# A change to a kernel

A Trainium2 kernel in Tile. Each change is traced through the code before it is run; then its result is given, and at the end why.

## The inputs

From the reference program:

~~~python
D_MODEL = 1024
BATCH = 1
SEQ = 256
DEPTH = 2
HEAD_DIM = 64
DIL_GROUPS = ((128, 1), (512, 4), (2048, 16))
HEADS_PER_DIL_GROUP = 4
N_HEADS_A = HEADS_PER_DIL_GROUP * len(DIL_GROUPS)
N_HEADS_B = 6
N_HEADS_C = 6
N_HEADS = N_HEADS_A + N_HEADS_B + N_HEADS_C
MIX_WIDTH = N_HEADS * HEAD_DIM
WIDTH_A = HEADS_PER_DIL_GROUP * HEAD_DIM
WIDTH_B = N_HEADS_B * HEAD_DIM
WIDTH_C = N_HEADS_C * HEAD_DIM
ROPE_DIM = HEAD_DIM // 4
ROPE_THETA = 500000.0
MOBA_BLOCK = 256
MOBA_TOPK = 3
MOBA_QCHUNK = 32
SB_QBLOCK = 128
D_FF = 4 * D_MODEL
N_BRANCHES = 3
NORM_EPS = 1e-6
IN_COLS = 3 * MIX_WIDTH + N_BRANCHES * D_MODEL
GRID_W = 64
CTX_LEN = 256
MIX_WIDTH_2 = D_MODEL
GROUP_WIDTH = MIX_WIDTH_2 // 2
N_Q_HEADS = GROUP_WIDTH // HEAD_DIM
N_KV_HEADS = N_Q_HEADS // 4
KV_WIDTH = N_KV_HEADS * HEAD_DIM
HYENA_WIDTH = GROUP_WIDTH
HYENA_ORDER = 2
HYENA_SHORT_CONV = 3
HYENA_EMB = 33
HYENA_HIDDEN = 64
HYENA_DECAY_TARGET = 1e-2
HYENA_SHORT_DECAY_PCT = 0.3
Q_BLOCK = 128
def setup_inputs(seed=0):
    out = dict(first_inputs(seed))
    for name, value in second_inputs(seed + 1).items():
        if name != "x":
            out[name + "_2"] = value
    return out
def setup_inputs(seed=0):
    import zlib
    import numpy as np
    out = dict(_drawn_inputs(seed))
    spreads = {}
    factors = {'glob_q_norm_2': 8.0,
     'glob_k_norm_2': 8.0,
     'hy_conv_b_2': 2.932,
     'win_q_norm_2': 8.0,
     'win_k_norm_2': 8.0,
     'win_sink_2': 8.0,
     'nat_q_norm_2': 8.0,
     'nat_k_norm_2': 8.0,
     'nat_rpb_2': 36.111}
    for name, (base, spread) in spreads.items():
        noise = np.random.default_rng([zlib.crc32(name.encode()), seed]).standard_normal(out[name].shape)
        drawn = base * np.exp(spread * noise) if base else spread * noise
        out[name] = jnp.asarray(drawn.astype(out[name].dtype))
    for name, factor in factors.items():
        out[name] = (out[name] * factor).astype(out[name].dtype)
    return out
~~~

## The kernel

This version passes the check below. Parts that the changes do not touch are left out, as marked.

~~~python
import functools
import math
from contextlib import ExitStack
import numpy as np
import concourse.bass as bass
import concourse.tile as tile
from concourse import mybir
F32 = mybir.dt.float32
F32R = mybir.dt.float32r
AF = mybir.ActivationFunctionType
ALU = mybir.AluOpType
PSUM = bass.MemoryType.PSUM
P = 128
T = 256
D = 1024
NCH = D // P
EPS = 1e-6
NEG = -1e30
def _rope1():
    inv = np.exp(np.float32(-math.log(500000.0)) * np.arange(0, 16, 2, dtype=np.float32) / np.float32(16)).astype(np.float32)
    ang = np.arange(T, dtype=np.float32)[:, None] * inv[None, :]
    cos, sin = np.cos(ang).T.astype(np.float32), np.sin(ang).T.astype(np.float32)
    c, s = np.ones((P, T), np.float32), np.zeros((P, T), np.float32)
    for h in (0, 64):
        c[h:h + 8], c[h + 8:h + 16] = cos, cos
        s[h:h + 8], s[h + 8:h + 16] = -sin, sin
    return c, s
# ... lines 28 to 32 left out
    add = lambda m: np.where(m, 0.0, NEG).astype(np.float32)
# ... lines 34 to 39 left out
    kk = np.arange(P)
    tri = -(kk[:, None] >= kk[None, :]).astype(np.float32)
    parts = {
        "ident": np.eye(P, dtype=np.float32),
        "mean": np.full((P, P), 1.0 / D, np.float32),
        "tri": tri,
        "neg1": np.full((P, P), -1.0, np.float32),
        "ropec": rc, "ropes": rs,
# ... lines 48 to 52 left out
MAGIC = 12582912.0
SIN = [(-1.0) ** i / math.factorial(2 * i + 1) for i in range(10)]
TWO_PI = (6.28125, 0.0019353071795864769)
HYPOS = 33
SHUF8 = [i ^ 8 if i < 16 else i for i in range(32)]
QK_A = [("q", 0), ("q", 1), ("q", 2), ("q", 3), ("q", 4), ("q", 5), ("k", 0), ("k", 1), ("k", 2), ("k", 3), ("k", 4), ("k", 5)]
QK_B = [("q", 6), ("q", 7), ("k", 6), ("k", 7), ("q", 8), ("k", 8)]
QK_C = [("q", 9), ("q", 10), ("k", 9), ("k", 10), ("q", 11), ("k", 11)]
QK_ORDER = QK_A + QK_B + QK_C
GATE_ORDER = [b * 8 + 2 * i + j for i in range(4) for b in range(3) for j in range(2)]
HYPOS = 33
PERM = np.concatenate([np.arange(64) + 64 * h for p in range(4) for h in (p, p + 4)])
def _consts2():
    t = np.arange(T)
    row, col = (t // 64).astype(np.float32), (t % 64).astype(np.float32)
# ... lines 68 to 111 left out
def _fm_tiles(w):
    k, f = w.shape
    return w.reshape(k // P, P, f // P, P).transpose(2, 1, 0, 3).reshape(f // P, P, k)
def _tm_tiles(w, n, m=2):
    f = w.shape[1]
    return w.reshape(NCH // m, m, P, f // n, n).transpose(3, 0, 2, 1, 4).reshape(f // n, NCH // m, P, m * n)
# ... lines 118 to 140 left out
    at = lambda names, sizes: dict(zip(names, np.cumsum((0,) + sizes)))
    off = at(("aq", "ak", "av", "hu", "ag", "hg"), (512, 128, 128, 1536, 512, 512))
# ... lines 143 to 145 left out
    off = at(("wq", "wk", "wv", "nq", "nk", "nv", "wg", "ng"), (512, 128, 128, 512, 512, 512, 512, 512))
# ... lines 147 to 169 left out
    row, cl = t // 64, t % 64
# ... lines 171 to 178 left out
class _K:
    NU = {"u": 36, "v": 16}
    def __init__(self, tc, ctx, ins):
        self.tc, self.nc, self.ins = tc, tc.nc, ins
        pool = lambda n, **kw: ctx.enter_context(tc.tile_pool(name=n, bufs=1, **kw))
        self.res, self.wp, self.up, self.tp = pool("res"), pool("w"), pool("u"), pool("t")
        self.ps = pool("ps", space=PSUM)
        self.log_table, self.tanhs = None, []
        self.pending, self.rate = [], 1
        self.flows, self.tail = [], None
    def psum(self, tag="mm"):
        return self.ps.tile([P, 512], F32, name="ps_" + tag, tag=tag, bufs={"mm": 3, "s": 2, "n": 1, "t": 1, "o": 1}[tag])
    def u(self, name, dtype=F32, tag="u"):
        return self.up.tile([P, 512], dtype, name=name, tag=tag, bufs=self.NU[tag])
    def pair(self, name, tag="u"):
        t = self.u(name, F32R, tag)
        return t[:, :T], t[:, T:]
    def parts(self, name):
        return self.u(name, F32R), self.u(name, F32R)
    def t2(self, name, dtype=F32, tag="q"):
        return self.tp.tile([P, 512], dtype, name=name, tag="t2" + tag, bufs={"a": 8, "q": 4, "h": 4}[tag])
    def t1(self, name, cols=T, tag="q"):
        if cols != T:
            return self.tp.tile([P, cols], F32, name=name, tag=f"t{cols}", bufs=24)
        return self.tp.tile([P, T], F32, name=name, tag="t1" + tag, bufs={"a": 2, "q": 4}[tag])
    def tmp(self, name, cols):
        return self.t1(name) if cols == T else self.t2(name)
    def load(self, src, name="c", tag="u"):
        t = self.u(name, tag=tag)
        t = t[:src.shape[0], :src.shape[1]]
        self.nc.sync.dma_start(t, src)
        return t
    def behind(self, ins, after):
        for i in after:
            self.tc.add_manual_dep(ins.ins, i.ins.name, mybir.DependencyInfo(mybir.DependencyClass.NoSync, mybir.DependencyReason.DATA),
                                   reason="order on an engine")
        return ins
    def table(self, after=(), name="natural_log_exp_and_others"):
        return self.behind(self.nc.scalar.preload_act_table_set(name), after)
    def split(self, hi, lo, v):
        self.nc.scalar.copy(hi, v)
        self.nc.vector.tensor_sub(lo, v, hi)
    def raw(self, src, n=1024, pieces=1):
        t = self.wp.tile([P, 1024], F32, name="raw", tag="raw", bufs=5)
        for i in range(pieces):
            s = slice(i * n // pieces, (i + 1) * n // pieces)
            self.nc.sync.dma_start(t[:, s], src[:, s])
        return t[:, :n]
    def weights(self, src, n=1024, pool=False, pieces=1):
        raw = self.raw(src, n, pieces)
        hi = self.wp.tile([P, 1024], F32R, name="hi", tag="hi", bufs=3)
        lo = self.wp.tile([P, 1024], F32R, name="lo", tag="lo", bufs=3)
        for i in range(pieces):
            s = slice(i * n // pieces, (i + 1) * n // pieces)
            self.nc.scalar.copy(hi[:, s], raw[:, s])
            (self.nc.gpsimd if pool else self.nc.vector).tensor_sub(lo[:, s], raw[:, s], hi[:, s])
        for _ in range(self.rate):
            if self.pending:
                self.pending.pop(0)()
        return hi, lo
    def pause(self, n=1):
        while n and self.flows:
            if next(self.flows[0], self) is self:
                self.flows.pop(0)
            else:
                n -= 1
    def drain(self, n=100):
        for flow in self.flows[:n]:
            for _ in flow:
                pass
        self.flows = self.flows[n:]
    def settle(self):
        if self.tail:
            fn, self.tail = self.tail, None
            fn()
    def stream(self, srcs, first=(), depth=1, pool=()):
        ahead = list(first)
        for i, src in enumerate(srcs):
            ahead.append(self.weights(src, pool=i in pool, pieces=2 if first and not i else 1))
            if len(ahead) > depth:
                yield ahead.pop(0)
        yield from ahead
    def mm3(self, out, w, x, start, stop):
        mm = self.nc.tensor.matmul
        (wh, wl), (xh, xl) = w, x
        mm(out, wh, xh, start=start, stop=False)
        mm(out, wh, xl, start=False, stop=False)
        mm(out, wl, xh, start=False, stop=stop)
    def fm(self, *args):
        _run(self.fmg(*args))
    def fmg(self, out, w, at, acts, start=True, stop=True):
        hi, lo = w
        n = len(acts)
        for c in range(n):
            s = slice((at + c) * P, (at + c + 1) * P)
            self.mm3(out, (hi[:, s], lo[:, s]), acts[c], start and c == 0, stop and c == n - 1)
            if c % 4 == 3:
                yield
    def tm(self, srcs, n, h, emit):
        acc = [self.psum() for _ in range(2)]
        for c2, src in enumerate(srcs):
            hi, lo = self.weights(src, 2 * n)
            for t, p in enumerate(acc):
                s = slice(t * P, (t + 1) * P)
                for c in (2 * c2, 2 * c2 + 1):
                    cs = slice((c % 2) * n, (c % 2 + 1) * n)
                    xh, xl = h[c]
                    self.mm3(p[:, :n], (xh[:, s], xl[:, s]), (hi[:, cs], lo[:, cs]), c == 0, c == NCH - 1)
                yield
        for t, p in enumerate(acc):
            emit(t, p[:, :n])
    def rsqrt(self, r, v, t):
        nc = self.nc
        self.last_ln = nc.scalar.activation(r, v, AF.Ln, bias=self.eps[:v.shape[0]])
        if self.log_table:
            self.behind(self.last_ln, [self.log_table])
        nc.scalar.activation(r, r, AF.Exp, scale=-0.5)
        nc.vector.scalar_tensor_tensor(t, v, EPS, r, op0=ALU.add, op1=ALU.mult)
        nc.vector.scalar_tensor_tensor(t, t, -0.5, r, op0=ALU.mult, op1=ALU.mult)
        nc.vector.scalar_tensor_tensor(r, t, 1.5, r, op0=ALU.add, op1=ALU.mult)
    def acc(self):
        return _Squares(self)
    def rstd(self, acc):
        p = self.psum("n")
        acc.mean(p[:, :T])
        r = self.tp.tile([P, T], F32, name="rstd", tag="rstd", bufs=3)
        self.rsqrt(r, p[:, :T], self.t1("nt"))
        return r
    def sigmoids(self, pairs):
        nc = self.nc
        with self.tc.issue_after(self.last_exp.ins):
            done = [nc.scalar.activation(out, x, AF.Sigmoid) for out, x in pairs]
        self.table(done)
    def exp(self, *args, **kw):
        self.last_exp = self.nc.scalar.activation(*args, **kw)
    def exp_rows(self, sb, mn, scale, src=None):
        ls = self.t1("ls", 1)
        self.exp(sb, sb if src is None else src, AF.Exp, scale=scale, bias=mn, accum_out=ls)
        return ls
class _Squares:
    def __init__(self, k):
        self.k, self.sum = k, k.tp.tile([P, T], F32, name="acc", tag="acc", bufs=2)
    def add(self, c, x, g=1.0):
        nc = self.k.nc
        if c == 0:
            nc.scalar.activation(self.sum, x, AF.Square, scale=g)
            return
        sq = self.k.tp.tile([P, T], F32, name="sq", tag="sq", bufs=2)
        nc.scalar.activation(sq, x, AF.Square, scale=g)
        if c == NCH - 1:
            self.last = sq
        else:
            nc.gpsimd.tensor_add(self.sum, self.sum, sq)
    def mean(self, p):
        for i, a in enumerate((self.sum, self.last)):
            self.k.nc.tensor.matmul(p, self.k.mean, a, start=i == 0, stop=i == 1)
    def mean_tok(self, p, t):
        for i, a in enumerate((self.sum, self.last)):
            self.k.nc.tensor.matmul(p, a[:, t * P:(t + 1) * P], self.k.mean[:, :2], start=i == 0, stop=i == 1)
def _run(pieces):
    for _ in pieces:
        pass
def _flow(parts):
    tail = None
    for part in parts:
        while True:
            try:
                next(part)
            except StopIteration as e:
                if tail:
                    tail()
                tail = e.value
                break
            if tail:
                tail()
                tail = None
            yield
    if tail:
        tail()
def _cut(parts, i):
    return tuple(t[:, i * T:(i + 1) * T] for t in parts)
def _bc(ap, n):
    return ap[:, None, :].to_broadcast([P, n, ap.shape[-1]])
def _v3(t):
    return t.rearrange("p (a b) -> p a b", b=T)
def _half(half):
    return slice(half * 64, half * 64 + 64)
WARM = 13
DEPTH = 2
POOL = (4, 7, 10)
PP = [((), ()), ((1,), ()), ((), (1,)), (1,), (), (), ()]
PA = [1, 1, 2, 1, 3, 1]
PB = [1, 2, 1, 2, 1]
def block1(k, x, first, layers=(0, 1), fill=None):
    nc, ins = k.nc, k.ins
    g1 = k.g1
    def gx(c, gi):
        g = g1[:, gi * 8 + c:gi * 8 + c + 1]
        hi, lo = k.pair("h")
        nc.scalar.activation(hi, x[c], AF.Copy, scale=g)
        nc.vector.scalar_tensor_tensor(lo, x[c], g, hi, op0=ALU.mult, op1=ALU.subtract)
        return hi, lo
    h = []
    for c in range(NCH):
        if c % 2 == 0 and k.start:
            k.start.pop(0)()
        h.append(gx(c, 2 * layers[0]))
    acc = None
    for l in layers:
        rstd = rtok = None
        qkt, vt, oT = {}, {}, []
        ct = [k.load(ins["c1"][:, 256 + 512 * i:768 + 512 * i], "c1") for i in range(5)]
        rope_ = ct[0]
        maska = (ct[1][:, :384], (ct[2], ct[3][:, :T]))
        maskb = (ct[1][:, 384:], (ct[3][:, T:],))
        maskc, tri = ct[4][:, :384], ct[4][:, 384:]
        def rstd_tok():
            p = k.psum("n")
            for t in range(2):
                acc.mean_tok(p[:, 2 * t:2 * t + 2], t)
            r = k.t1("rtok", 4)
            k.rsqrt(r, p[:, :4], k.t1("ntok", 4))
            return r
        late = []
        def qk_block(b, rope):
            nonlocal acc
            p = k.psum()
            for f in range(2):
                yield from k.fmg(p[:, f * T:(f + 1) * T], next(wqk), 0, h)
            if acc is None:
                acc = k.acc()
                for c in range(NCH):
                    acc.add(c, x[c])
            def post():
                out = k.u("qk")
                if rope:
                    t, sh = k.t2("qs"), k.t2("sh")
                    nc.vector.stream_shuffle(sh, p, SHUF8)
                    nc.vector.tensor_tensor(_v3(t), _v3(p), _bc(rope_[:, :T], 2), op=ALU.mult)
                    nc.vector.tensor_tensor(_v3(sh), _v3(sh), _bc(rope_[:, T:], 2), op=ALU.mult)
                    nc.vector.tensor_add(out, t, sh)
                else:
                    nc.vector.tensor_tensor(_v3(out), _v3(p), _bc(rstd, 2), op=ALU.mult)
                for f in range(2):
                    qkt[QK_ORDER[2 * b + f]] = out[:, f * T:(f + 1) * T]
            if b > 1:
                post()
                return
            late.append(post)
            def posts():
                nonlocal rstd, rtok
                rstd, rtok = k.rstd(acc), rstd_tok()
                nc.vector.tensor_tensor(_v3(rope_), _v3(rope_), _bc(rstd, 2), op=ALU.mult)
                late[0]()
                k.pending.insert(0, late[1])
            return posts if b else None
        def v_group(n):
            def emit(t, p):
                v = k.u("v")[:, :384]
                nc.scalar.activation(v, p, AF.Copy, scale=rtok[:, 2 * t:2 * t + 1])
                vt[n, t] = v
            yield from k.tm([ins["wv"][l, n, i] for i in range(4)], 384, h, emit)
        def pv(o, heads, pT, start, stop):
            for t in range(2):
                for half in range(2):
                    n, off = divmod(heads[half], 6)
                    out, p = (o[_half(half), P * t:T], pT[half][:, T * t:T * t + T - P * t])
                    nc.tensor.matmul(out, vt[n, t][:, off * 64:off * 64 + 64], p, start=start and t == 0, stop=stop and t == 1)
        def softmax_pair(hs, masks):
            ng = len(hs[0])
            prob = []
            for qt in range(2):
                nk = (qt + 1) * P
                sbs = [[k.t2("sb", tag="a")] + ([k.t1("sb", tag="a")] if ng * nk > 512 else []) for _ in range(2)]
                prev = [1e30, 1e30]
                per = 512 // nk
                for i, g in enumerate(range(0, ng, per)):
                    n = min(ng - g, per)
                    sp = [k.psum("s") for _ in range(2)]
                    for j in range(n):
                        for half in range(2):
                            hd, ps = hs[half][g + j], _half(half)
                            nc.tensor.matmul(sp[half][:, j * nk:(j + 1) * nk], qkt["q", hd // 2][ps, qt * P:(qt + 1) * P],
                                             qkt["k", hd // 2][ps, :nk], start=True, stop=True)
                    mask = masks[1][i] if qt else masks[0]
                    for half in range(2):
                        mn = k.t1("mn", 1)
                        nc.vector.tensor_tensor_reduce(out=sbs[half][i][:, :n * nk], in0=sp[half][:, :n * nk], in1=mask, scale=-0.125,
                                                       scalar=prev[half], op0=ALU.add, op1=ALU.min, accum_out=mn)
                        prev[half] = mn
                    if g + per < ng:
                        k.pause(PA[0])
                for half in range(2):
                    sb = [s[:, :min(512, ng * nk - 512 * i)] for i, s in enumerate(sbs[half])]
                    ls = [k.exp_rows(s, prev[half], -1.0) for s in sb]
                    if len(sb) > 1:
                        nc.vector.tensor_add(ls[0], ls[0], ls[1])
                    nc.vector.reciprocal(ls[0], ls[0])
                    for s in sb:
                        nc.vector.tensor_scalar(s, s, ls[0], None, op0=ALU.mult)
                    prob.append(sb)
                k.settle()
                k.pause(PA[1 + qt])
            o = k.psum("o")
            for g in range(ng):
                pT = []
                for half in range(2):
                    tp = k.psum("tn"[half])
                    p0, p1 = prob[half], prob[2 + half]
                    nc.tensor.transpose(tp[:, :P], p0[0][:, g * P:(g + 1) * P], k.ident)
                    nc.tensor.transpose(tp[:, P:T], p1[g // 2][:, g % 2 * T:g % 2 * T + P], k.ident)
                    nc.tensor.transpose(tp[:, T:T + P], p1[g // 2][:, g % 2 * T + P:(g % 2 + 1) * T], k.ident)
                    pT.append(k.t2("pT", tag="a"))
                    nc.scalar.copy(pT[half][:, :384], tp[:, :384])
                k.pause(PA[3])
                if g < ng - 1:
                    pv(o, [hs[half][g] for half in range(2)], pT, g == 0, False)
            def tail():
                pv(o, [hs[half][ng - 1] for half in range(2)], pT, ng == 1, True)
                output(o)
            k.tail = tail
        def stick_pair(hds):
            sps, aa, ze = [k.psum("s") for _ in range(2)], [], []
            for t in range(2):
                for half in range(2):
                    ps, hd = _half(half), hds[half]
                    q, kk = qkt["q", hd // 2][ps], qkt["k", hd // 2][ps]
                    nc.tensor.matmul(sps[half][:, t * T:(t + 1) * T - P * t], kk[:, t * P:(t + 1) * P], q[:, t * P:], start=True, stop=True)
            for half in range(2):
                z, e = (k.t2(n, tag="a")[:, :384] for n in ("z", "e"))
                nc.vector.scalar_tensor_tensor(z, sps[half][:, :384], 0.125, maskc, op0=ALU.mult, op1=ALU.add)
                nc.scalar.activation(e, z, AF.Abs)
                nc.scalar.activation(e, e, AF.Exp, scale=-1.0)
                nc.scalar.activation(e, e, AF.Ln, bias=1.0)
                nc.vector.scalar_tensor_tensor(e, z, 0.0, e, op0=ALU.max, op1=ALU.add)
                ze.append((z, e))
            k.settle()
            k.pause(PA[4])
            for half, (z, e) in enumerate(ze):
                a = k.t2("a", tag="a")[:, :384]
                lp = k.psum("tn"[half])
                nc.tensor.matmul(lp[:, :T], tri, e[:, :T], start=True, stop=False)
                nc.tensor.matmul(lp[:, P:T], k.neg1, e[:, T:T + P], start=False, stop=True)
                nc.tensor.matmul(lp[:, T:T + P], tri, e[:, T:T + P], start=True, stop=True)
                nc.vector.tensor_add(a, lp[:, :384], z)
                k.exp(a, a, AF.Exp)
                aa.append(a)
            k.pause(PA[5])
            def tail():
                o = k.psum("o")
                pv(o, hds, aa, True, True)
                output(o)
            k.tail = tail
        def output(o):
            hi, lo = k.pair("oT", "v")
            k.split(hi, lo, o[:, :T])
            oT.append((hi, lo))
        gates = {}
        def gate(b):
            p = k.psum()
            for f in range(2):
                yield from k.fmg(p[:, f * T:(f + 1) * T], k.weights(ins["wg"][l, 2 * b + f]), 0, h)
            gt = k.u("gt")
            nc.vector.tensor_tensor(_v3(gt), _v3(p), _bc(rstd, 2), op=ALU.mult)
            gates[b % 3, b // 3] = gt
        wqk = k.stream([ins["wqk"][l, i] for i in range(len(first), 12)], first, DEPTH, POOL)
        first = ()
        _run(_flow([qk_block(b, True) for b in range(6)] + [v_group(0), v_group(1)]))
        wqk = k.stream([ins["wqk"][l, i] for i in range(12, 18)])
        k.flows = [_flow([qk_block(b, True) for b in range(6, 9)] + [v_group(2)])]
        for p in range(2):
            softmax_pair([[g * 4 + 2 * p + half for g in range(3)] for half in range(2)], maska)
        k.drain()
        wqk = k.stream([ins["wqk"][l, i] for i in range(18, 24)])
        k.flows = [_flow([qk_block(b, False) for b in range(9, 12)] + [v_group(3)])]
        for p in range(6, 9):
            softmax_pair([[2 * p], [2 * p + 1]], maskb)
# ... lines 556 to 560 left out
        k.drain()
        k.sigmoids([(g, g) for _, g in sorted(gates.items(), key=lambda i: i[0][::-1])] + (fill(l, 0) if fill else []))
        mg = []
        def split_mg(m):
            for f in range(2):
                hi, lo = k.pair("mg")
                k.split(hi, lo, m[:, f * T:(f + 1) * T])
                mg.append((hi, lo))
        for b in range(4):
            ws = [k.weights(ins["wo"][l, 2 * b + f]) for f in range(2)]
            if b:
                split_mg(m)
            m = k.t2("m")
            for i, (c0, n) in enumerate(((0, 2), (2, 3), (5, 3))):
                p = k.psum(("mm", "s", "mm")[i])
                for f in range(2):
                    k.fm(p[:, f * T:(f + 1) * T], ws[f], c0, oT[c0:c0 + n])
                t = k.t2("mt") if i else m
                nc.vector.tensor_mul(t, p, gates[i, b])
                if i:
                    nc.gpsimd.tensor_add(m, m, t)
        h = []
        acc = k.acc()
        early = []
        for c in range(2):
            early.append((k.psum(), k.weights(ins["wo"][l, 8 + c])))
            k.fm(early[c][0][:, :T], early[c][1], 0, mg[:6], True, False)
        split_mg(m)
        for c in range(NCH):
            if c < 2:
                p, w = early[c]
                k.fm(p[:, :T], w, 6, mg[6:], False, True)
            else:
                p = k.psum()
# ... lines 595 to 599 left out
        for hf in range(2):
            u = []
            for b in range(8 * hf, 8 * hf + 8):
# ... lines 603 to 609 left out
                if fill:
                    fill(l, 1)
                r, uh, ul = k.t2("r"), k.u("uh", F32R, "v"), k.u("ul", F32R, "v")
                nc.scalar.activation(r, p, AF.Relu)
                nc.vector.tensor_mul(r, r, r)
                k.split(uh, ul, r)
                for f in range(2):
                    s = slice(f * T, (f + 1) * T)
                    u.append((uh[:, s], ul[:, s]))
            if hf:
                h = []
                if l == layers[-1]:
                    acc2 = k.acc()
            for c in range(NCH):
# ... lines 624 to 631 left out
                if hf:
                    if l != layers[-1]:
                        h.append(gx(c, 2 * l + 2))
                    acc.add(c, x[c])
                    if l == layers[-1]:
                        acc2.add(c, x[c], g1[:, 32 + c:33 + c])
    if fill:
# ... lines 639 to 641 left out
    if fill:
        gg = k.res.tile([P, NCH], F32, name="gg")
# ... lines 644 to 648 left out
        rr = k.tp.tile([P, T], F32, name="rstd", tag="rstd", bufs=3)
        k.rsqrt(rr, v, k.t1("nt"))
        nc.vector.tensor_mul(rr, rr, rf)
        hx = modulate(k, x, lambda c: gg[:, c:c + 1], lambda c: k.ada[:, 0, c, 0:1], rr, 2)
    def finish(after=()):
        for c in range(NCH):
            k.behind(nc.vector.scalar_tensor_tensor(x[c], x[c], g1[:, 32 + c:33 + c], rf, op0=ALU.mult, op1=ALU.mult), after)
    if fill:
        return hx, finish
    finish()
def ada(k):
    nc, ins, g2 = k.nc, k.ins, k.g2
    sc = k.res.tile([P, NCH, 2], F32, name="sc")
    e = k.res.tile([P, NCH, 2], F32, name="sce")
    b = k.res.tile([P, 2, 24], F32, name="bada")
    out = k.res.tile([P, 2, 24, 2], F32, name="adaT")
# ... lines 665 to 668 left out
    groups = [[(l, s) for s in range(4)] for l in range(2)] + [[(l, s) for l in range(2) for s in (4, 5)]]
    for i, group in enumerate(groups):
        ps = k.psum("o")
        for c in range(NCH):
            raws = [k.raw(ins["wada"][i, c, :, 1024 * n:1024 * n + 1024]) for n in range(2)]
            for g in range(4):
                nc.tensor.matmul(ps[32 * g:32 * g + 2, :], sc[:, c, :], raws[g // 2][:, 512 * (g % 2):512 * (g % 2) + 512],
                                 start=c == 0, stop=c == NCH - 1)
            if c < NCH - 1:
                yield
        rows = k.t2("rows")
        nc.gpsimd.memset(rows, 0.0)
        tp = k.psum("o")
        for g in range(4):
            r = slice(32 * g, 32 * g + 2)
            nc.scalar.copy(rows[r, :], ps[r, :])
        for j in range(4):
            nc.tensor.transpose(tp[:, j * P:(j + 1) * P], rows[:, j * P:(j + 1) * P], k.ident)
        tv = tp.rearrange("p (a b) -> p a b", b=P)
        for g, (l, s) in enumerate(group):
            nc.vector.tensor_tensor(out[:, l, 4 * s:4 * s + 4, :], tv[:, :, 32 * g:32 * g + 2],
                                    b[:, l, 4 * s:4 * s + 4, None].to_broadcast([P, 4, 2]), op=ALU.add)
# ... lines 691 to 696 left out
def hyena_spectra(k, spec):
# ... lines 698 to 728 left out
    ny = k.res.tile([P, 4], F32, name="ny")
    nyr = k.res.tile([P, 4], F32R, name="nyr")
# ... lines 731 to 787 left out
def context(k):
    nc, ins = k.nc, k.ins
    cx = []
    for c in range(0, NCH, 2):
        t = k.u("cx")
        nc.sync.dma_start(_v3(t), ins["ctx"][:, c:c + 2])
        cx += [t[:, :T], t[:, T:]]
    return cx
# ... lines 796 to 798 left out
    def chunk(c):
        hi, lo = h[c]
        t = k.t1("mt")
        nc.vector.scalar_tensor_tensor(t, xs[c], scale(c), r, op0=ALU.mult, op1=ALU.mult)
        nc.scalar.activation(hi, t, AF.Identity, bias=shift(c))
        nc.vector.scalar_tensor_tensor(lo, t, shift(c), hi, op0=ALU.add, op1=ALU.subtract)
# ... lines 805 to 812 left out
def modnorm(k, xs, l, j, rate=0):
    acc = k.acc()
    for c in range(NCH):
        acc.add(c, xs[c])
    adc = lambda which: lambda c: k.ada[:, l, 8 * which + c, j:j + 1]
    return modulate(k, xs, adc(1), adc(0), k.rstd(acc), rate)
def block2(k, x, spec):
# ... lines 820 to 823 left out
    g8 = k.res.tile([P, 22], F32, name="g8")
    nc.vector.tensor_scalar(g8, g2[:, :22], 0.125, None, op0=ALU.mult)
    nsink = k.res.tile([P, 8], F32, name="nsink")
# ... lines 827 to 829 left out
    def proj(src, b, hs, pool=()):
        ws = [k.weights(src[2 * b + f], pool=f in pool) for f in range(2)]
        out = []
        for h in hs:
            p = k.psum()
            for f in range(2):
                yield from k.fmg(p[:, f * T:(f + 1) * T], ws[f], 0, h)
            out.append(p)
        return out
# ... lines 839 to 856 left out
    def silu2(p, tanh):
        out = k.u("sg")
        k.tanhs.append(k.behind(nc.scalar.activation(out, p, AF.Tanh, scale=0.5), [tanh]))
        nc.vector.scalar_tensor_tensor(out, out, 1.0, p, op0=ALU.add, op1=ALU.mult)
        return [out[:, :T], out[:, T:]]
    def values(p, tag="u"):
        vf, out = k.t1("vf"), k.u("vt", tag=tag)
        nc.scalar.copy(vf, p)
        def later():
            tp = k.psum("n")
            for t in range(2):
                nc.tensor.transpose(tp[:, t * P:(t + 1) * P], vf[:, t * P:(t + 1) * P], k.ident)
            nc.scalar.copy(out[:, :T], tp[:, :T])
        return [out[:, :P], out[:, P:T]], later
    def attend(out, q, keys, vs, mask=None, sc=None):
        nk = sum(a[0].shape[-1] for a in keys)
        n0 = keys[0][0].shape[-1] if mask else 0
        nt = nk // P
        pT = [[k.t2("pT", tag="a") for _ in range(nt // 2)] for _ in range(2)]
# ... lines 876 to 911 left out
        for t in range(2):
            for half in range(2):
# ... lines 914 to 918 left out
                k.pause(PB[2])
        def tail():
            o = k.psum("o")
            for i in range(nt):
                for half in range(2):
                    nc.tensor.matmul(o[_half(half), :T], vs[half][i][:, :64], _v3(pT[half][i // 2])[:, i % 2, :], start=i == 0, stop=i == nt - 1)
            nc.scalar.copy(out, o[:, :T])
        k.tail = tail
    def attend_pairs(fn, out, start=0, stop=2):
        for i in range(start, stop):
            os_ = k.u("os", tag="v")
            for f in range(2):
                out.append(os_[:, f * T:(f + 1) * T])
                fn(out[-1], 2 * i + f)
    def gated(o, sg, out):
        y = k.t1("y")
        nc.vector.scalar_tensor_tensor(y, sg, 0.5, o, op0=ALU.mult, op1=ALU.mult)
        hi, lo = k.pair("y")
        k.split(hi, lo, y)
        out.append((hi, lo))
    def project_out(y, j, xx):
        for c in range(NCH):
            p = k.psum()
            k.fm(p[:, :T], k.weights(ins["wo2"][0, c]), 0, y)
            nc.vector.scalar_tensor_tensor(xx[c], p[:, :T], adc(0, 2, c, j), xx[c], op0=ALU.mult, op1=ALU.add)
    def tables():
        fw, gi = (k.u("fwh", F32R), k.u("fwl", F32R)), [(k.u("gih", F32R), k.u("gil", F32R)) for _ in range(2)]
        k.split(*fw, k.raw(ins["hfw"], 512))
        raw = k.raw(ins["hgi"])
        for i in range(2):
            k.split(*gi[i], raw[:, 512 * i:512 * i + 512])
        return fw, gi
    vs, qs, os_, kt, parts = [None, None], [[], []], [[], []], k.parts("kall"), {}
    def kv(s):
        p, = yield from proj(ins["w2e"], 6, hs[s:s + 1], PP[0][s])
        vs[s], values_ = values(p[:, T:])
        norm = qknorm(p[:, :T], T, "gk", s == 1, False, _cut(kt, s))
        def later():
            values_()
            norm()
        return later
    def query(s, b):
        p, = yield from proj(ins["w2e"], 7 + b, hs[s:s + 1], PP[1][s])
        q = k.parts("q")
        qs[s] += [_cut(q, 0), _cut(q, 1)]
        return qknorm(p, 512, "gq", s == 1, True, q)
# ... lines 965 to 977 left out
    class Conv:
        def __init__(self, s, o):
            self.s, self.o = s, o
        def front(self):
            self.sides = []
            for half, op in enumerate((ALU.add, ALU.subtract)):
                e = k.t2("he", tag="h")
                for i in range(2):
                    z = _v3(parts[self.s, self.o, i])
                    nc.vector.tensor_tensor(e[:, i * T:(i + 1) * T].rearrange("p (a b) -> p a b", a=2), z[:, :, :P], z[:, :, 255:127:-1], op=op)
                tp = k.psum("tn"[half])
                for c in range(4):
                    nc.tensor.transpose(tp[:, c * P:(c + 1) * P], e[:, c * P:(c + 1) * P], k.ident)
                eh, el = k.u("eh", F32R, "v"), k.u("el", F32R, "v")
                k.split(eh, el, tp)
                self.sides.append((eh, el))
        def middle(self):
            Ae, Ao, Be, Bo, Ny = sp[self.o]
            self.Y = []
            for cols, ms in ((((0, 0), (1, 2)), (Ae, Be, Ny)), (((1, 3), (0, 1)), (Ao, Bo, Ao))):
                zp = []
                for side, col in cols:
                    q = k.psum("s")
                    w = slice(P * col, P * col + P)
                    k.mm3(q, (fw[0][:, w], fw[1][:, w]), self.sides[side], True, True)
                    zp.append(q)
                for m0, m1, op in ((ms[0], ms[1], ALU.subtract), (ms[1], ms[2], ALU.add)):
                    t0, t1 = k.t2("h0", tag="h"), k.t2("h1", tag="h")
                    nc.vector.tensor_mul(t0, zp[0], m0)
                    nc.vector.tensor_mul(t1, zp[1], m1)
                    nc.vector.tensor_tensor(t0, t0, t1, op=op)
                    yh, yl = k.u("Yh", F32R, "v"), k.u("Yl", F32R, "v")
                    k.split(yh, yl, t0)
                    self.Y.append((yh, yl))
                k.pause(PB[3])
        def back(self):
            s, o = self.s, self.o
            for i in range(2):
                out = k.psum("o")
                for c in (2 * i, 2 * i + 1):
                    w = slice(c * P, c * P + P)
                    for n, (yh, yl) in enumerate(self.Y):
                        gh, gl = gi[n // 2]
                        g = slice(T * (n % 2), T * (n % 2) + T)
                        k.mm3(out[:, (c % 2) * T:(c % 2) * T + T], (yh[:, w], yl[:, w]), (gh[:, g], gl[:, g]), n == 0, n == 3)
                nc.vector.tensor_mul(parts[s, o + 1, i], out, parts[s, o + 1, i])
    hx, finish = (yield) or (None, None)
    hs = [k.hc, hx or modnorm(k, x, 0, 0)]
    _run(_flow([kv(0)] + [query(0, b) for b in range(2)]))
    k.flows = [_flow([kv(1)] + [query(1, b) for b in range(2)])]
    for s in range(2):
# ... lines 1029 to 1033 left out
        v = vs[0] + vs[1] if s else vs[0]
        vh = [[a[:, _half(half)] for a in v] for half in range(2)]
        attend_pairs(lambda o, pr: attend(o, qs[s][pr], keys, vh), os_[s])
    k.pause()
    k.settle()
# ... lines 1039 to 1041 left out
    def spectra(o):
        ts = [k.t2("spec", tag="a") for _ in range(5)]
        for i, t in enumerate(ts):
            nc.sync.dma_start(t, spec[o][:, i, :])
        sp.append(ts)
    def gates(b):
        for s, p in enumerate((yield from proj(ins["w2e"], 9 + b, hs, PP[3] if b == 0 else ()))):
            for f, g in enumerate(silu2(p, tanh)):
                gated(os_[s][2 * b + f] if b < 2 else parts[s, 2, b - 2][:, f * T:(f + 1) * T], g, ys[s])
    ys = [[], []]
    convs = [Conv(s, o) for o in range(2) for s in (1, 0)]
    k.flows = [_flow([hyena_in(b) for b in (4, 5)])]
    spectra(0)
    for i, conv in enumerate(convs):
        if i == 2:
            k.drain()
# ... lines 1058 to 1073 left out
    band = k.load(ins["band"], "band")
    kw, vw = k.parts("kw"), [None, None]
    q, sg, os_, kn, vn = {}, [], [], {}, {}
    def queries(b, g, eighth):
        p, = yield from proj(ins["w2o"], b, [hx], PP[4] if b < 5 else PP[5])
        t = k.parts("q")
        for f in range(2):
            q[2 * (b - 3) + f] = _cut(t, f)
        return qknorm(p, 512, g, eighth, True, t)
    def window():
        todo = []
        for s, p in enumerate((yield from proj(ins["w2o"], 0, hs, PP[4]))):
            vw[1 - s], values_ = values(p[:, T:], "v")
            todo += [values_, qknorm(p[:, :T], T, "wk", s == 1, False, _cut(kw, 1 - s))]
        return lambda: [f() for f in todo[::2] + todo[1::2]]
    def near_keys(b):
        todo = []
        for s, p in enumerate((yield from proj(ins["w2o"], 1 + b, hs, PP[6]))):
            kn[b, s] = k.parts("kn")
            todo.append(qknorm(p, 512, "nk", False, False, kn[b, s]))
        return lambda: [f() for f in todo]
    def near_values(b):
        ws = [k.weights(ins["w2v"][b, i]) for i in range(2)]
        for s in range(2):
            p = k.psum()
            for t in range(2):
                for c in range(NCH):
                    hi, lo = ws[c // 4]
                    cs = slice((c % 4) * T, (c % 4 + 1) * T)
                    xh, xl = hs[s][c]
                    ts = slice(t * P, (t + 1) * P)
                    k.mm3(p[:, t * T:(t + 1) * T], (xh[:, ts], xl[:, ts]), (hi[:, cs], lo[:, cs]), c == 0, c == NCH - 1)
                    if c % 4 == 3:
                        yield
            vn[b, s] = k.u("vn", tag="v")
            nc.scalar.copy(vn[b, s], p)
    def neighbours(o, pr):
        bias = [k.load(ins["rpb"][2 * pr + half], "rpb", "v") for half in range(2)]
        b = pr // 2
        at = [(2 * pr + half) % 4 * 64 for half in range(2)]
        attend(o, q[4 + pr], [_cut(kn[b, s], pr % 2) for s in (1, 0)],
               [[vn[b, s][:, t * T + a:t * T + a + 64] for s in (1, 0) for t in range(2)] for a in at], bias)
    def gate(b):
        p, = yield from proj(ins["w2o"], 7 + b, [hx])
        sg.extend(silu2(p, tanh))
    def project(at):
        y = []
        for c in range(at, at + 4):
            gated(os_[c], sg[c], y)
        for c in range(NCH):
            p = k.psum()
            yield from k.fmg(p[:, :T], k.weights(ins["wo2"][1, c, :, at * P:(at + 4) * P], 4 * P), 0, y)
            nc.vector.scalar_tensor_tensor(x[c], p[:, :T], adc(1, 2, c, 0), x[c], op0=ALU.mult, op1=ALU.add)
    _run(_flow([queries(3 + b, "wq", True) for b in range(2)] + [window(), near_keys(0)]))
    vh = [[v[:, _half(half)] for v in vw[0] + vw[1]] for half in range(2)]
    k.flows = [_flow([queries(5, "nq", False), near_values(0), near_keys(1), queries(6, "nq", False)])]
    attend_pairs(lambda o, pr: attend(o, q[pr], [_cut(kw, 0), _cut(kw, 1)], vh, [band, band], 2 * pr), os_)
    k.drain()
    tanh = k.table([k.last_ln], "exp_and_others")
    k.flows = [_flow([near_values(1)]), _flow([gate(b) for b in range(4)] + [project(0)])]
    attend_pairs(neighbours, os_, 0, 1)
    if len(k.flows) > 1:
        k.drain(1)
    attend_pairs(neighbours, os_, 1, 2)
    k.pause(2)
    k.settle()
    k.drain()
    _run(project(4))
def _program(tc, ins, out, stop=7):
    nc = tc.nc
    with ExitStack() as ctx:
        k = _K(tc, ctx, ins)
        k.table()
        k.neg1 = k.res.tile([P, P], F32, name="neg1")
        nc.gpsimd.memset(k.neg1, -1.0)
        p = k.psum("o")
        for _ in range(WARM):
            nc.tensor.matmul(p[:, :P], k.neg1, k.neg1, start=True, stop=True)
        k.g1 = k.res.tile([P, 40], F32, name="g1")
        nc.scalar.dma_start(k.g1, ins["g1"])
        x = [k.res.tile([P, T], F32, name=f"x{c}") for c in range(NCH)]
        raw = k.wp.tile([P, 1024], F32, name="raw", tag="raw", bufs=5)
        hi = k.wp.tile([P, 1024], F32R, name="hi", tag="hi", bufs=3)
        lo = k.wp.tile([P, 1024], F32R, name="lo", tag="lo", bufs=3)
        cut = [slice(0, 256), slice(256, 512), slice(512, 1024)]
        for c in range(NCH):
            (nc.scalar if c % 2 else nc.sync).dma_start(x[c], ins["x"][:, c])
            if c in (0, 1, 3):
                at = cut[(0, 1, None, 2)[c]]
                nc.sync.dma_start(raw[:, at], ins["wqk"][0, 0, :, at])
        first = [(hi, lo)]
        k.start = [functools.partial(k.split, hi[:, at], lo[:, at], raw[:, at]) for at in cut]
        im = k.res.tile([P, 2 * P], F32, name="im")
        k.pending.append(lambda: nc.sync.dma_start(im, ins["c1"][:, :2 * P]))
        k.ident, k.mean = im[:, :P], im[:, P:]
        k.eps = k.res.tile([P, 1], F32, name="eps")
        nc.gpsimd.memset(k.eps, EPS)
        bo = k.res.tile([P, 2 * P], F32, name="bo")
        k.g2 = k.res.tile([P, 78], F32, name="g2")
        k.blk, k.ones = bo[:, :P], bo[:, P:]
        dp = ctx.enter_context(tc.tile_pool(name="dp", bufs=1, space=bass.MemoryType.DRAM))
        spec = [dp.tile([P, 5, 512], F32, name=f"spec{o}") for o in range(2)]
        steps, more = ada(k), hyena_spectra(k, spec)
        calls = 0
        def rest():
            yield from steps
            k.hc = modnorm(k, context(k), 0, 1, 1)
        def fill(l, at):
            nonlocal calls
            if at == 0:
                if l == 0:
                    nc.sync.dma_start(bo, ins["blk"])
                    nc.sync.dma_start(k.g2, ins["g2"])
                return next(steps) if l == 0 else []
            if at == 1:
                calls += 1
                if l == 0 or calls % 2 == 0:
                    next(more, None)
                if calls % 2:
                    next(left if l else steps, None)
            if (l, at) == (1, 3):
                _run(left)
                _run(more)
# ... lines 1197 to 1201 left out
        if stop & 4:
            if not stop & 2:
                k.last_exp = nc.scalar.activation(k.neg1[:, :1], k.neg1[:, :1], AF.Copy)
                k.sigmoids(fill(0, 0))
                fill(1, 3)
# ... lines 1207 to 1213 left out
def kernel(**inputs):
    import concourse.bacc as bacc
    from concourse.bass_utils import run_bass_kernel_spmd
    arrays = _layout(inputs)
    nc = bacc.Bacc("TRN2", target_bir_lowering=False, num_devices=1)
    ins = {n: nc.dram_tensor(n, a.shape, mybir.dt.from_np(a.dtype), kind="ExternalInput").ap() for n, a in arrays.items()}
    out = nc.dram_tensor("out_0_dram", (P, NCH, T), F32, kind="ExternalOutput").ap()
    with tile.TileContext(nc) as tc:
        _program(tc, ins, out)
    r = run_bass_kernel_spmd(nc, [arrays], core_ids=[0])
    got = np.asarray(r.results[0]["out_0_dram"])
    return np.ascontiguousarray(got.transpose(2, 1, 0)).reshape(1, T, D)
~~~

## The check

Each version is built for the chip and then run in the instruction-level simulator with its race detector on. The run must end, and the outputs must be finite and agree with the reference within bounds. A version can fail by a data race, a semaphore race, a deadlock, NaN or inf, wrong values, a read of memory that it has not written, or a refusal by the build. The simulator fills memory that was never written with NaN and refuses most reads of bytes that still belong to an earlier tile. Tile gives a tile its slot at its first write; tiles of one tag take their slots in the order in which the code first writes them, while other ready work may be reordered; a deadlock over slots is found when the kernel is built.

## Change 1, to the kernel above

~~~diff
--- before.py
+++ after.py
@@ -341,6 +341,7 @@
 def _flow(parts):
     tail = None
     for part in parts:
+        n = 0
         while True:
             try:
                 next(part)
@@ -349,7 +350,8 @@
                     tail()
                 tail = e.value
                 break
-            if tail:
+            n += 1
+            if tail and n == TAIL:
                 tail()
                 tail = None
             yield
@@ -367,6 +369,7 @@
 DEPTH = 2
 POOL = (4, 7, 10)
 PP = [((), ()), ((1,), ()), ((), (1,)), (1,), (), (), ()]
+TAIL = 1
 PA = [1, 1, 2, 1, 3, 1]
 PB = [1, 2, 1, 2, 1]
 def block1(k, x, first, layers=(0, 1), fill=None):
@@ -391,7 +394,9 @@
         rope_ = ct[0]
         maska = (ct[1][:, :384], (ct[2], ct[3][:, :T]))
         maskb = (ct[1][:, 384:], (ct[3][:, T:],))
-        maskc, tri = ct[4][:, :384], ct[4][:, 384:]
+        maskc = ct[4][:, :384]
+        if l == layers[0]:
+            nc.scalar.copy(k.tri, ct[4][:, 384:])
         def rstd_tok():
             p = k.psum("n")
             for t in range(2):
@@ -442,8 +447,7 @@
             for t in range(2):
                 for half in range(2):
                     n, off = divmod(heads[half], 6)
-                    out, p = (o[_half(half), P * t:T], pT[half][:, T * t:T * t + T - P * t])
-                    nc.tensor.matmul(out, vt[n, t][:, off * 64:off * 64 + 64], p, start=start and t == 0, stop=stop and t == 1)
+                    nc.tensor.matmul(o[_half(half), P * t:T], vt[n, t][:, off * 64:off * 64 + 64], pT[half][t], start=start and t == 0, stop=stop and t == 1)
         def softmax_pair(hs, masks):
             ng = len(hs[0])
             prob = []
@@ -488,8 +492,9 @@
                     nc.tensor.transpose(tp[:, :P], p0[0][:, g * P:(g + 1) * P], k.ident)
                     nc.tensor.transpose(tp[:, P:T], p1[g // 2][:, g % 2 * T:g % 2 * T + P], k.ident)
                     nc.tensor.transpose(tp[:, T:T + P], p1[g // 2][:, g % 2 * T + P:(g % 2 + 1) * T], k.ident)
-                    pT.append(k.t2("pT", tag="a"))
-                    nc.scalar.copy(pT[half][:, :384], tp[:, :384])
+                    pt = k.t2("pT", tag="a")
+                    nc.scalar.copy(pt[:, :384], tp[:, :384])
+                    pT.append((pt[:, :T], pt[:, T:384]))
                 k.pause(PA[3])
                 if g < ng - 1:
                     pv(o, [hs[half][g] for half in range(2)], pT, g == 0, False)
@@ -498,31 +503,43 @@
                 output(o)
             k.tail = tail
         def stick_pair(hds):
-            sps, aa, ze = [k.psum("s") for _ in range(2)], [], []
+            sps = [k.psum("s") for _ in range(2)]
             for t in range(2):
                 for half in range(2):
                     ps, hd = _half(half), hds[half]
                     q, kk = qkt["q", hd // 2][ps], qkt["k", hd // 2][ps]
                     nc.tensor.matmul(sps[half][:, t * T:(t + 1) * T - P * t], kk[:, t * P:(t + 1) * P], q[:, t * P:], start=True, stop=True)
-            for half in range(2):
-                z, e = (k.t2(n, tag="a")[:, :384] for n in ("z", "e"))
-                nc.vector.scalar_tensor_tensor(z, sps[half][:, :384], 0.125, maskc, op0=ALU.mult, op1=ALU.add)
+            z0, e0, ze = (k.t2(n, tag="a") for n in ("z", "e", "ze"))
+            zs, es, parts = (z0, ze[:, :T]), (e0, ze[:, T:]), []
+            for t, (z, e) in enumerate(zip(zs, es)):
+                n = T - P * t
+                for half in range(2):
+                    at = slice(t * T, t * T + n)
+                    nc.vector.scalar_tensor_tensor(z[:, half * n:half * n + n], sps[half][:, at], 0.125, maskc[:, at], op0=ALU.mult, op1=ALU.add)
                 nc.scalar.activation(e, z, AF.Abs)
                 nc.scalar.activation(e, e, AF.Exp, scale=-1.0)
                 nc.scalar.activation(e, e, AF.Ln, bias=1.0)
                 nc.vector.scalar_tensor_tensor(e, z, 0.0, e, op0=ALU.max, op1=ALU.add)
-                ze.append((z, e))
+                if t:
+                    both = k.t2("eb", F32R, "a")
+                    parts.append((both[:, :T], both[:, T:]))
+                else:
+                    parts.append((k.t2("eh", F32R, "a"), k.t2("el", F32R, "a")))
+                k.split(*parts[t], e)
             k.settle()
             k.pause(PA[4])
-            for half, (z, e) in enumerate(ze):
-                a = k.t2("a", tag="a")[:, :384]
-                lp = k.psum("tn"[half])
-                nc.tensor.matmul(lp[:, :T], tri, e[:, :T], start=True, stop=False)
-                nc.tensor.matmul(lp[:, P:T], k.neg1, e[:, T:T + P], start=False, stop=True)
-                nc.tensor.matmul(lp[:, T:T + P], tri, e[:, T:T + P], start=True, stop=True)
-                nc.vector.tensor_add(a, lp[:, :384], z)
-                k.exp(a, a, AF.Exp)
-                aa.append(a)
+            lps = [k.psum("tn"[t]) for t in range(2)]
+            mm = nc.tensor.matmul
+            for i in range(2):
+                mm(lps[0], k.tri, parts[0][i], start=i == 0, stop=False)
+            for i in range(2):
+                mm(_v3(lps[0])[:, :, P:], k.neg1r, parts[1][i], start=False, stop=i == 1)
+            for i in range(2):
+                mm(lps[1][:, :T], k.tri, parts[1][i], start=i == 0, stop=i == 1)
+            for z, lp in zip(zs, lps):
+                nc.vector.tensor_add(z, lp[:, :z.shape[-1]], z)
+                k.exp(z, z, AF.Exp)
+            aa = [[z[:, half * n:half * n + n] for z, n in zip(zs, (T, P))] for half in range(2)]
             k.pause(PA[5])
             def tail():
                 o = k.psum("o")
@@ -1144,8 +1161,10 @@
     with ExitStack() as ctx:
         k = _K(tc, ctx, ins)
         k.table()
+        k.tri, k.neg1r = (k.res.tile([P, P], F32R, name=n) for n in ("tri", "neg1r"))
         k.neg1 = k.res.tile([P, P], F32, name="neg1")
         nc.gpsimd.memset(k.neg1, -1.0)
+        nc.gpsimd.tensor_copy(k.neg1r, k.neg1)
         p = k.psum("o")
         for _ in range(WARM):
             nc.tensor.matmul(p[:, :P], k.neg1, k.neg1, start=True, stop=True)
~~~

### Trace

1. The hunks in order.
- `_flow`: a counter `n` per part; the tail fires at `n == TAIL`.
- `TAIL = 1` is added.
- `block1`: local `tri` is dropped; `nc.scalar.copy(k.tri, ct[4][:, 384:])` runs in the first layer only.
- `pv`: the moving operand becomes `pT[half][t]`.
- `softmax_pair`: `pT` holds the slices `[:, :T]` and `[:, T:384]`.
- `stick_pair`: tiles are arranged by key block `t` with both heads side by side. Tag `t2a` (bufs 8) gets z, e, ze, eh, el, eb. The matmuls into PSUM tags "t" and "n" become float32r.
- `_program`: two new F32R tiles `tri` and `neg1r` of [128,128]; `nc.gpsimd.tensor_copy(k.neg1r, k.neg1)`.

2. `_flow`. After the first successful `next(part)`, `n` is 1 and the tail fires, as before. `tail` is then None until the part ends, and the StopIteration branch is unchanged. The trace order is the same.

3. `pv`. The old slice was `T*t : T*t + T - P*t`, which is 0:256 for t=0 and 256:384 for t=1. The new pair is the same two slices, so `softmax_pair` computes what it did.

4. `k.tri`. `ct[4]` is `c1[:, 2304:2816]`, and columns 384:512 give [128,128], the shape of `k.tri`. It is written once, at `l == layers[0]`, before any `stick_pair`. The tile is in `res`, so layer 1 still reads valid data. The values are 0 and -1, exact in any rounding. A ScalarE copy into F32R is the form of `split`'s `nc.scalar.copy(hi, v)`. The copy waits on the sync-queue load of `ct[4]`, which depends only on a "u" slot, so ScalarE is delayed but no cycle forms. The calls to `block1` lie in left-out lines of `_program`; `layers[0]` holds for the first layer of any call.

5. `neg1r`. It follows `memset(k.neg1, -1.0)` on GpSimd. The Trainium skill, GPSIMD Engine Reference, warns that consecutive Pool instructions do not order the cores against each other. Here each core reads only its own 16 partitions, and Tile tracks the dependency. Both operands are SBUF. GpSimd writing F32R already occurs in `weights` with `pool=True` (`tensor_sub(lo...)`), and `tensor_copy` is a listed GpSimd operation. The two tiles add 1 KiB per partition; the SBUF total cannot be formed with lines left out.

6. Shapes of z and e. For t=0, n=256 and `at` = 0:256. The halves fill z0[:, 0:256] and z0[:, 256:512], so all 512 columns are written before `Abs` reads them. For t=1, n=128 and `at` = 256:384. The halves fill ze[:, 0:128] and ze[:, 128:256], which is all of `ze[:, :T]`; e is `ze[:, 256:512]`. The score matmuls write `sps[half]` columns 0:256 and 256:384, the columns read. `maskc[:, at]` matches the old column alignment. Nothing unwritten is read, and each VectorE op has one PSUM input.

7. Splits. At t=0, eh and el are [128,512] against e0 [128,512]. At t=1, `both` gives two [128,256] halves against `ze[:, T:]`. Using hi plus lo keeps e near fp32 precision, and the weights are exact, so no third product is needed.

8. Slots of `t2a`. One call writes z0, e0, eh, el, ze, eb: 6 tiles. z0 and ze stay live as `aa` until the tail, which the next call runs at `k.settle()`, traced after all six new tiles are written. The peak is at most 2 + 6 = 8, within bufs 8. The previous e0 is released after its split, and eh, el and eb after that call's own matmuls, which need only "t" and "n" banks freed by earlier work. The first call follows a `softmax_pair` with ng=1, whose pending tail holds 2 `pT` tiles: again at most 8. The call loop is left out (lines 556 to 560). Do flows run in `k.pause` need a ninth tile? `gate` uses "mm", "u" and weight tags; `qk_block` uses tag "q". The count fits with no margin.

9. Accumulation in `lps[0]`. Matmul i=0 has `start=True` and writes all 512 columns, exactly one bank. Matmul i=1 accumulates. The `neg1r` matmuls write columns 128:256 and 384:512 with `start=False`. The Trainium skill, PSUM — Partial Sum Buffer, states that such a matmul adds where the bit is set, and any matmul write sets it; all 512 columns were set by i=0. The column order matches: `parts[1]` holds half 0 in 0:128 and half 1 in 128:256, and these land on queries 128:256 of each half. `lps[1][:, :T]` is its own bank and its own group. The sums equal the old three matmuls per head.

10. Operand legality of `mm(_v3(lps[0])[:, :, P:], k.neg1r, parts[1][i])`. The output is [128,2,128] with a gap, and the moving operand is a flat [128,256]. The element counts agree at 256, the inner runs are contiguous, and the later step of 256 elements stays inside the bank row. The same PSUM page speaks of strided outputs setting bits only on addressed columns, so the hardware takes them. Whether the builder demands equal shapes between output and moving operand, the Trainium skill does not say; no printed line of the passing code has a 3-D matmul output. This remains the open risk. Stationary and moving are both F32R, with 128 columns, as in `mm3`.

11. In-place exp. `tensor_add(z, lp[:, :z.shape[-1]], z)` reads 512 columns of `lps[0]` and 256 of `lps[1]`, all written in step 9. The output overlaps its input exactly. The earlier readers of z (`Abs` on ScalarE, the max-add on VectorE) are ordered by Tile's write-after-read tracking. `aa[half]` gives z0[:, half*256:+256] and ze[:, half*128:+128], matching `o[..., 0:256]` and `o[..., 128:256]` in `pv`. z0 and ze are F32, as `vt` is.

12. Banks "t" and "n", bufs 1 each. Both are allocated after the pause and are last read by the `tensor_add` directly after, before `k.pause(PA[5])`. No traced work between allocation and last read asks for either tag, so they cannot block each other.

13. Forecast. Indices, written bytes, accumulation bits and slot counts all close. The riskiest new access is the strided accumulate into `_v3(lps[0])[:, :, P:]`; its values are closed by `mm(lps[0], k.tri, parts[0][i], start=i == 0, stop=False)`, which sets the bits of the whole bank first. A refusal of the 3-D output by the build is possible but not shown by any printed line, and the fit of 8 slots comes second. The version is expected to pass.

Verdict before the run: it passes the check (chance of passing: 72 in 100).

### Result

The version passed the check.

## Why change 1 passed

A near version failed with a data race:

~~~text
PsumBankConflict: PSUM bank conflict (core 0): PE WRITE(ps_s_1705) and the earlier PE WRITE(ps_s_1705) both use PSUM bank 5, partitions 0-31, and nothing orders them: the earlier instruction is PE instruction #910 and engine PE is only synchronized with PE instructions through #873. PSUM collision: two Tensor Engine matmuls from different row tiles (stationary operands at SBUF partitions 0 and 64, tiling mode 64x128) write the same PSUM bank quadrant (partitions 0-127 and 0-127) without ordering. The PE array runs different row tiles of one tiling mode concurrently; on trn2 this is NRT error 1004 (PSUM_COLLISION) at 4 or more fp32 columns per matmul and silently wrong sums at 1-2 columns.
[cut]
~~~

From that version to this one:

~~~diff
--- before.py
+++ after.py
@@ -506,16 +506,15 @@
             sps = [k.psum("s") for _ in range(2)]
             for t in range(2):
-                n = T - P * t
                 for half in range(2):
                     ps, hd = _half(half), hds[half]
                     q, kk = qkt["q", hd // 2][ps], qkt["k", hd // 2][ps]
-                    nc.tensor.matmul(sps[t][:, half * n:half * n + n], kk[:, t * P:(t + 1) * P], q[:, t * P:], start=True, stop=True)
+                    nc.tensor.matmul(sps[half][:, t * T:(t + 1) * T - P * t], kk[:, t * P:(t + 1) * P], q[:, t * P:], start=True, stop=True)
             z0, e0, ze = (k.t2(n, tag="a") for n in ("z", "e", "ze"))
             zs, es, parts = (z0, ze[:, :T]), (e0, ze[:, T:]), []
             for t, (z, e) in enumerate(zip(zs, es)):
                 n = T - P * t
-                mask = maskc[:, t * T:t * T + n][:, None, :].to_broadcast([P, 2, n])
-                halves = lambda x: x[:, :2 * n].rearrange("p (a b) -> p a b", a=2)
-                nc.vector.scalar_tensor_tensor(halves(z), halves(sps[t]), 0.125, mask, op0=ALU.mult, op1=ALU.add)
+                for half in range(2):
+                    at = slice(t * T, t * T + n)
+                    nc.vector.scalar_tensor_tensor(z[:, half * n:half * n + n], sps[half][:, at], 0.125, maskc[:, at], op0=ALU.mult, op1=ALU.add)
                 nc.scalar.activation(e, z, AF.Abs)
                 nc.scalar.activation(e, e, AF.Exp, scale=-1.0)
~~~

The easiest place to break was the score matmuls at the top of `stick_pair`. The rewrite lays z and e out by key block with both heads side by side, and the near version carried that layout into PSUM: `sps[t][:, half * n:half * n + n]`. The stationary operand `kk` is sliced by `_half(half)`, so half 0 starts at SBUF partition 0 and half 1 at 64, two row tiles. Both then wrote one `ps_s` tile on all 128 partitions. The message matches: two PE writes to `ps_s_1705`, bank 5, stationary operands at partitions 0 and 64; these score matmuls are the only PE writes that the diff between the two versions changes.

The rule comes from the message and agrees with the Trainium skill, PSUM — Partial Sum Buffer: different row tiles of one tiling mode may not write one bank and quadrant unsynchronised, even at disjoint columns.

This version keeps `sps[half][:, t * T:(t + 1) * T - P * t]`, so each bank receives one row tile only, and the side-by-side layout is built afterwards by VectorE, one `scalar_tensor_tensor` per half. The new matmuls into `lps` hold both heads in one bank, but `k.tri` and `k.neg1r` span all 128 rows from partition 0, so no second row tile exists. The strided accumulate adds correctly because the `start=i == 0` matmul first writes all 512 columns. A chip run: not run.

The trace in hindsight. The forecast was right. One clause of step 10 is false as written: only the stationary operand `k.neg1r` has 128 columns, while the moving operand `parts[1][i]` has 256. Steps 6, 8 and 9 decided it: columns 0:256 and 256:384, at most 2 + 6 = 8 slots of `t2a`, and all 512 columns set before the strided accumulate all recount correctly. The trace missed the risk that the near version exposes: step 6 read `sps[half]` for written columns only and never checked row tiles per bank, nor did step 9 for `lps`. The result settles step 10's doubt (the build accepts the 3-D matmul output), the slot fit of step 8 and the space left open in step 5. Steps 4, 5 and 8 rested partly on left-out lines.

To carry over. When a change packs two heads side by side, check each PSUM tile for matmuls whose stationary operands start at different partitions (0 and 64): such row tiles of one tiling mode, if nothing orders their writes, need separate banks on shared output partitions, even at disjoint columns.
